# A change to a kernel

A Trainium2 kernel in Tile. Each change is traced through the code before it is run; then its result is given, and at the end why.

## The inputs

From the reference program:

~~~python
D_MODEL = 1024
BATCH = 1
SEQ = 256
DEPTH = 2
HEAD_DIM = D_MODEL // 16
DIL_GROUPS = ((128, 1), (512, 4), (2048, 16))
DIL_HEADS_PER_GROUP = 4
DIL_HEADS = len(DIL_GROUPS) * DIL_HEADS_PER_GROUP
DIL_WIDTH = DIL_HEADS * HEAD_DIM
DIL_OUT = DIL_HEADS_PER_GROUP * HEAD_DIM
DIL_BLOCK = 128
SB_HEADS = 8
SB_WIDTH = SB_HEADS * HEAD_DIM
SB_BLOCK = 128
CONV_CH = D_MODEL // 2
CONV_WIDTH = 31
N_BRANCH = 3
IN_SPLITS = (3 * DIL_WIDTH, 3 * DIL_WIDTH + 3 * SB_WIDTH, 3 * DIL_WIDTH + 3 * SB_WIDTH + 2 * CONV_CH)
IN_COLS = IN_SPLITS[-1] + N_BRANCH * D_MODEL
D_FF = ((8 * D_MODEL // 3 + 127) // 128) * 128
N_EXPERTS = 8
TOP_K = 2
D_FF_EXPERT = D_FF
MOE_BLOCK = 256
N_DENSE = (DEPTH + 1) // 2
N_MOE = DEPTH // 2
EPS = 1e-6
ALIBI_MAX_BIAS = 8.0
kernel_name = 'hybrid_dilated_stickbreak_conformer_moe'
_drawn_inputs = setup_inputs
def setup_inputs(seed: int = 0) -> dict:
    key = jax.random.key(seed)
    ks = jax.random.split(key, 22)
    L = DEPTH
    def nrm(k, shape, scale):
        return jax.random.normal(k, shape, jnp.float32) * scale
    def gain(k, shape):
        return 1.0 + 0.02 * jax.random.normal(k, shape, jnp.float32)
    return {
        'x': nrm(ks[0], (BATCH, SEQ, D_MODEL), 1.0),
        'attn_norm_g': gain(ks[1], (L, D_MODEL)),
        'w_in': nrm(ks[2], (L, D_MODEL, IN_COLS), D_MODEL ** -0.5),
        'q_norm_g': gain(ks[3], (L, HEAD_DIM)),
        'k_norm_g': gain(ks[4], (L, HEAD_DIM)),
        'conv_w': nrm(ks[5], (L, CONV_WIDTH, CONV_CH), CONV_WIDTH ** -0.5),
        'conv_b': nrm(ks[6], (L, CONV_CH), 0.02),
        'conv_norm_g': gain(ks[7], (L, CONV_CH)),
        'conv_norm_b': nrm(ks[8], (L, CONV_CH), 0.02),
        'w_branch_a': nrm(ks[9], (L, DIL_OUT, D_MODEL), DIL_OUT ** -0.5),
        'w_branch_b': nrm(ks[10], (L, SB_WIDTH, D_MODEL), SB_WIDTH ** -0.5),
        'w_branch_c': nrm(ks[11], (L, CONV_CH, D_MODEL), CONV_CH ** -0.5),
        'w_out': nrm(ks[12], (L, D_MODEL, D_MODEL), D_MODEL ** -0.5),
        'ffn_norm_g': gain(ks[13], (L, D_MODEL)),
        'w_ffn_gate': nrm(ks[14], (N_DENSE, D_MODEL, D_FF), D_MODEL ** -0.5),
        'w_ffn_up': nrm(ks[15], (N_DENSE, D_MODEL, D_FF), D_MODEL ** -0.5),
        'w_ffn_down': nrm(ks[16], (N_DENSE, D_FF, D_MODEL), D_FF ** -0.5),
        'w_router': nrm(ks[17], (N_MOE, D_MODEL, N_EXPERTS), D_MODEL ** -0.5),
        'b_router': nrm(ks[18], (N_MOE, N_EXPERTS), 0.01),
        'w_exp_gate': nrm(ks[19], (N_MOE, N_EXPERTS, D_MODEL, D_FF_EXPERT), D_MODEL ** -0.5),
        'w_exp_up': nrm(ks[20], (N_MOE, N_EXPERTS, D_MODEL, D_FF_EXPERT), D_MODEL ** -0.5),
        'w_exp_down': nrm(ks[21], (N_MOE, N_EXPERTS, D_FF_EXPERT, D_MODEL), D_FF_EXPERT ** -0.5),
    }
def setup_inputs(seed=0):
    import zlib
    import numpy as np
    out = dict(_drawn_inputs(seed))
    spreads = {}
    factors = {'q_norm_g': 3.214, 'k_norm_g': 3.967, 'conv_norm_b': 3.302, 'conv_norm_g': 2.882}
    for name, (base, spread) in spreads.items():
        noise = np.random.default_rng([zlib.crc32(name.encode()), seed]).standard_normal(out[name].shape)
        drawn = base * np.exp(spread * noise) if base else spread * noise
        out[name] = jnp.asarray(drawn.astype(out[name].dtype))
    for name, factor in factors.items():
        out[name] = (out[name] * factor).astype(out[name].dtype)
    return out
~~~

## The kernel

This version passes the check below.

~~~python
from contextlib import ExitStack
import concourse.bass as bass
import concourse.tile as tile
from concourse import mybir
from concourse._compat import with_exitstack
F32 = mybir.dt.float32
F32R = mybir.dt.float32r
I32 = mybir.dt.int32
U32 = mybir.dt.uint32
AF = mybir.ActivationFunctionType
ALU = mybir.AluOpType
AX = mybir.AxisListType
P = 128
D = 1024
S = 256
TT = S // P
KT = D // P
L = 2
HD = 64
NG = 3
HPG = 4
NHA = NG * HPG
NHB = 8
CCH = 512
CT = CCH // P
TAPS = 31
DFF = 2816
FT = DFF // P
NE = 8
EPS = 1e-6
RAW_BUFS = 5
PART_BUFS = 4
SLABS = 19
MORE_BUFS = 6
AHEAD = 3
POOL_EVERY = 1000000
MOE_SLABS = 10
CONV_DVE = 2
COL_QK_A = 0
COL_V_A = 1536
COL_Q_B = 2304
COL_K_B = 2816
COL_V_B = 3328
COL_U_VAL = 3840
COL_U_GATE = 4352
COL_GATES = 4864
DIL = (1, 4, 16)
REACH = (128, 512, 2048)
BIG = 1e30
C_ID = 0
C_TRI = C_ID + P
C_ONE = C_TRI + P
C_IOTA = C_ONE + P
C_DIST = C_IOTA + S
C_SBM = C_DIST + NG * S
C_COLS = C_SBM + P
R_AG = 0
R_FG = R_AG + L * KT
R_NG = R_FG + L * KT
R_NB = R_NG + L * CT
R_CB = R_NB + L * CT
R_QG = R_CB + L * CT
R_KG = R_QG + L
R_TAP = R_KG + L
R_WR = R_TAP + L * TAPS * CT
R_BR = R_WR + KT * NE
R_COLS = R_BR + NE
def _constants():
    import numpy as np
    c = np.zeros((P, C_COLS), np.float32)
    c[:, C_ID:C_ID + P] = np.eye(P, dtype=np.float32)
    p = np.arange(P)[:, None]
    k = np.arange(S)[None, :]
    for g in range(NG):
        dist = p + P - k
        ok = (dist >= 0) & (dist % DIL[g] == 0) & (dist <= REACH[g])
        c[:, C_DIST + g * S:C_DIST + (g + 1) * S] = np.where(ok, dist, BIG * 100)
    kk = np.arange(P)[None, :]
    c[:, C_SBM:C_SBM + P] = np.where(kk < p, 0.0, -BIG)
    c[:, C_TRI:C_TRI + P] = (p < kk).astype(np.float32)
    c[:, C_ONE:C_ONE + P] = 1.0
    c[:, C_IOTA:C_IOTA + S] = k
    return c
def _columns(h):
    import numpy as np
    def chan(a):
        return a.reshape(-1, P).T
    parts = [chan(h["attn_norm_g"]), chan(h["ffn_norm_g"]), chan(h["conv_norm_g"]), chan(h["conv_norm_b"]),
             chan(h["conv_b"]), np.concatenate([h["q_norm_g"].T] * 2), np.concatenate([h["k_norm_g"].T] * 2),
             chan(h["conv_w"]),
             h["w_router"][0].reshape(KT, P, NE).transpose(1, 0, 2).reshape(P, KT * NE),
             np.broadcast_to(h["b_router"], (P, NE))]
    return np.ascontiguousarray(np.concatenate(parts, axis=1))
class _Stream:
    UNIT = 1024
    def __init__(self, tc, raw_pool, part_pool, ahead):
        self.tc = tc
        self.nc = tc.nc
        self.raw_pool = raw_pool
        self.part_pool = part_pool
        self.ahead = ahead
        self.plan = []
        self.units = []
        self.raws = {}
        self.more_pool = None
        self.hold = None
        self.pin = 0
        self.turn = -1
        self.made = 0
        self.used = 0
    def raw_tile(self, shape):
        n = RAW_BUFS + (MORE_BUFS if self.more_pool else 0)
        self.turn = (self.turn + 1) % n
        pool = self.raw_pool if self.turn < RAW_BUFS else self.more_pool
        return pool.tile(shape, F32, tag="raw", name="raw")
    def add(self, key, srcs, kn, n):
        ci = len(self.plan)
        self.plan.append((srcs, kn, n))
        ku = self.UNIT // n
        for u in range(kn // ku):
            self.units.append((key, ci, u, ku, n))
    def _make(self):
        nc = self.nc
        key, ci, u, ku, n = self.units[self.made]
        self.made += 1
        srcs, kn, _ = self.plan[ci]
        if ci not in self.raws:
            raw = self.raw_tile([P, kn * n])
            view = raw.rearrange("p (k n) -> p k n", n=n)
            c = 0
            for src in srcs:
                w = src.shape[-1]
                nc.sync.dma_start(view[:, :, c:c + w], src)
                c += w
            self.raws = {ci: raw}
        part = self.raws[ci][:, u * self.UNIT:(u + 1) * self.UNIT]
        hi = self.part_pool.tile([P, self.UNIT], F32R, tag="hi", name="hi")
        lo = self.part_pool.tile([P, self.UNIT], F32R, tag="lo", name="lo")
        ins = [nc.scalar.activation(hi, part, AF.Copy),
               (nc.gpsimd if self.made % POOL_EVERY == 0 else nc.vector).tensor_tensor(
                   lo, part, hi.bitcast(F32), op=ALU.subtract)]
        if self.pin:
            self.pin -= 1
            for i in ins:
                self.tc.keep_in_program_order(i)
        return (key, hi.rearrange("p (k n) -> p k n", n=n), lo.rearrange("p (k n) -> p k n", n=n))
    def start(self):
        self.queue = []
        self._fill()
    def _fill(self):
        while (self.made < len(self.units) and self.made - self.used < self.ahead
               and self.units[self.made][0] != self.hold):
            self.queue.append(self._make())
    def next(self, key):
        if not self.queue:
            self.queue.append(self._make())
        k, hi, lo = self.queue.pop(0)
        assert k == key, (k, key)
        self.used += 1
        self._fill()
        return hi, lo
@with_exitstack
def tile_kernel(ctx, tc, x, w_in, w_branch_a, w_branch_b, w_branch_c, w_out, ffn_norm_g, w_ffn_gate,
                w_ffn_up, w_ffn_down, w_exp_gate, w_exp_up, w_exp_down, columns, consts, out, dbg=None):
    nc = tc.nc
    dbg = dbg or {}
    pe, act, dve, pool = nc.tensor, nc.scalar, nc.vector, nc.gpsimd
    cst = ctx.enter_context(tc.tile_pool(name="cst", bufs=1))
    raw_pool = ctx.enter_context(tc.tile_pool(name="raw", bufs=RAW_BUFS))
    part_pool = ctx.enter_context(tc.tile_pool(name="part", bufs=PART_BUFS))
    hp = ctx.enter_context(tc.tile_pool(name="hp", bufs=1))
    small = ctx.enter_context(tc.tile_pool(name="small", bufs=4))
    dense = ExitStack()
    slab = dense.enter_context(tc.tile_pool(name="slab", bufs=SLABS))
    work = dense.enter_context(tc.tile_pool(name="work", bufs=2))
    ps_mm = ctx.enter_context(tc.tile_pool(name="ps_mm", bufs=4, space=bass.MemoryType.PSUM))
    ps_ax = ctx.enter_context(tc.tile_pool(name="ps_ax", bufs=4, space=bass.MemoryType.PSUM))
    def mm_bank(name):
        return ps_mm.tile([P, 512], F32, tag="mm", name=name)
    def ax_bank(name):
        return ps_ax.tile([P, 512], F32, tag="ax", name=name)
    def T(shape, name, dt=F32):
        return slab.tile(shape, dt, tag="T", name=name)
    def tA(shape, name, dt=F32):
        return work.tile(shape, dt, tag="tA", name=name, bufs=2)
    def tB(shape, name, dt=F32):
        return work.tile(shape, dt, tag="tB", name=name, bufs=4)
    def tC(shape, name, dt=F32):
        return work.tile(shape, dt, tag="tC", name=name, bufs=3)
    def dump(name, ap):
        if name in dbg:
            nc.sync.dma_start(dbg[name], ap)
    con = cst.tile([P, C_DIST], F32, name="con")
    att = work.tile([P, C_COLS - C_DIST], F32, tag="att", name="att", bufs=1)
    cols = cst.tile([P, R_COLS], F32, name="cols")
    xs = [cst.tile([P, D], F32, name=f"x{t}") for t in range(TT)]
    nc.scalar.dma_start(con[:, :P], consts[:, :P])
    for t in range(TT):
        nc.sync.dma_start(xs[t], x[0, t * P:(t + 1) * P, :])
    nc.scalar.dma_start(cols, columns)
    nc.scalar.dma_start(con[:, P:], consts[:, P:C_DIST])
    nc.scalar.dma_start(att, consts[:, C_DIST:])
    ident = con[:, C_ID:C_ID + P]
    ones = con[:, C_ONE:C_ONE + P]
    half = cst.tile([P, 16], F32, name="half")
    pool.memset(half, -0.5)
    zero = cst.tile([P, 1], F32, name="zero")
    pool.memset(zero, 0.0)
    wr = cols[:, R_WR:R_WR + KT * NE].rearrange("p (k e) -> p k e", e=NE)
    brow = cols[:, R_BR:R_BR + NE]
    def col(r):
        return cols[:, r:r + 1]
    ws = _Stream(tc, raw_pool, part_pool, ahead=AHEAD)
    def k_tiles(w, k0, kn, c0, n):
        return w[k0 * P:(k0 + kn) * P, c0:c0 + n].rearrange("(k p) n -> p k n", p=P)
    def plan_proj(key, ws_c0, n):
        kn = 2 * _Stream.UNIT // (n * len(ws_c0))
        for k0 in range(0, KT, kn):
            ws.add(key, [k_tiles(w, k0, kn, c0, n) for w, c0 in ws_c0], kn, n * len(ws_c0))
    def plan_rows(key, w, k):
        for k0 in range(0, k, 2):
            ws.add(key, [k_tiles(w, k0, 2, 0, D)], 2, D)
    def plan_swiglu(key, wg, wu, wd, by_half):
        for c in range(0, DFF - 256, 512):
            plan_proj(key + "_g", [(wg, c)], 512)
            plan_proj(key + "_u", [(wu, c)], 512)
        plan_proj(key + "_gu", [(wg, DFF - 256), (wu, DFF - 256)], 256)
        if by_half:
            for h in range(2):
                for k0 in range(0, FT, 4):
                    kn = min(4, FT - k0)
                    ws.add(key + "_dh", [k_tiles(wd, k0, kn, h * 512, 512)], kn, 512)
        else:
            plan_rows(key + "_d", wd, FT)
    FFC = [(c, min(512, DFF - c)) for c in range(0, DFF, 512)]
    GATE_ORDER = (0, 2, 1)
    for l in range(L):
        for c in range(3):
            plan_proj("qk_a", [(w_in[l], COL_QK_A + 512 * c)], 512)
        plan_proj("v_a", [(w_in[l], COL_V_A)], 512)
        plan_proj("v_a", [(w_in[l], COL_V_A + 512)], 256)
        plan_proj("u_g", [(w_in[l], COL_U_GATE)], 512)
        plan_proj("u_v", [(w_in[l], COL_U_VAL)], 512)
        plan_proj("q_b", [(w_in[l], COL_Q_B)], 512)
        plan_proj("k_b", [(w_in[l], COL_K_B)], 512)
        plan_proj("v_b", [(w_in[l], COL_V_B)], 512)
        for i in GATE_ORDER:
            for c in range(2):
                plan_proj("gate", [(w_in[l], COL_GATES + i * D + c * 512)], 512)
        plan_rows("br", w_branch_a[l], 2)
        plan_rows("br", w_branch_c[l], 4)
        plan_rows("br", w_branch_b[l], 4)
        plan_rows("w_out", w_out[l], 8)
        if l == 0:
            plan_swiglu("f", w_ffn_gate[0], w_ffn_up[0], w_ffn_down[0], False)
    def plan_experts():
        for e in range(NE):
            plan_swiglu("e", w_exp_gate[0, e], w_exp_up[0, e], w_exp_down[0, e], e == NE - 1)
    plan_experts()
    def mm3(dst, ahi, alo, whi, wlo, first, last):
        pe.matmul(dst, ahi, whi, start=first, stop=False)
        pe.matmul(dst, alo, whi, start=False, stop=False)
        pe.matmul(dst, ahi, wlo, start=False, stop=last)
    side = {"pe": [], "conv": [], "rate": 0}
    def later(ticks, fn):
        side["pe"].append([ticks, fn])
    def tick():
        for _ in range(side["rate"]):
            if side["conv"]:
                side["conv"].pop(0)()
        due = [e for e in side["pe"] if e[0] <= 1]
        side["pe"] = [[n - 1, f] for n, f in side["pe"] if n > 1]
        for _, f in due:
            f()
    def flush():
        while side["pe"] or side["conv"]:
            tick()
    def project(key, hhi, hlo, n, banks, w=P, off=0):
        nk = KT
        k = 0
        while k < nk:
            whi, wlo = ws.next(key)
            for j in range(whi.shape[1]):
                for t, b in enumerate(banks):
                    s = slice(off + t * w, off + (t + 1) * w)
                    mm3(b[:, :n], hhi[:, k + j, s], hlo[:, k + j, s], whi[:, j, :], wlo[:, j, :],
                        k + j == 0, k + j == nk - 1)
            k += whi.shape[1]
            tick()
    def row_product(key, nk, lhs, nt, banks, half_major=False):
        k = 0
        while k < nk:
            un = [ws.next(key) for _ in range(2)]
            order = ([(t, h) for h in range(2) for t in range(nt)] if half_major
                     else [(t, h) for t in range(nt) for h in range(2)])
            for t, h in order:
                for j, (whi, wlo) in enumerate(un):
                    ahi, alo = lhs(k + j, t)
                    mm3(banks[t][h], ahi, alo, whi[:, 0, h * 512:(h + 1) * 512],
                        wlo[:, 0, h * 512:(h + 1) * 512], k + j == 0, k + j == nk - 1)
            k += 2
            tick()
    def split_evac(hi, lo, src, scale=None):
        if scale is None:
            act.activation(hi, src, AF.Copy)
            dve.tensor_tensor(lo, src, hi.bitcast(F32), op=ALU.subtract)
        else:
            act.activation(hi, src, AF.Copy, scale=scale)
            dve.scalar_tensor_tensor(lo, src, scale, hi.bitcast(F32), op0=ALU.mult, op1=ALU.subtract)
    def square_sum(rs, t):
        act.activation(T([P, D], "junk"), xs[t], AF.Square, accum_out=rs[:, t:t + 1])
    def rstd_of(rs):
        dve.tensor_scalar(rs, rs, 1.0 / D, EPS, op0=ALU.mult, op1=ALU.add)
        pool.tensor_tensor(rs, rs, half[:, :TT], op=ALU.pow)
    def rms_rstd(name):
        rs = small.tile([P, TT], F32, tag="rstd", name=name, bufs=2)
        for t in range(TT):
            square_sum(rs, t)
        rstd_of(rs)
        return rs
    def gained_transpose(g_row):
        hi = hp.tile([P, KT, S], F32R, tag="hhi", name="hhi")
        lo = hp.tile([P, KT, S], F32R, tag="hlo", name="hlo")
        for kp in range(KT // 2):
            b = ax_bank("xT")
            for j in range(2):
                k = 2 * kp + j
                for t in range(TT):
                    pe.transpose(b[:, j * S + t * P:j * S + (t + 1) * P], xs[t][:, k * P:(k + 1) * P], ident)
            for j in range(2):
                k = 2 * kp + j
                split_evac(hi[:, k, :], lo[:, k, :], b[:, j * S:(j + 1) * S], col(g_row + k))
        return hi, lo
    def head_T(nat, name, scale):
        tl = T([P, 4, S], name)
        for pp in range(2):
            b = ax_bank("hT")
            for j in range(2):
                c = 2 * pp + j
                for t in range(TT):
                    pe.transpose(b[:, j * S + t * P:j * S + (t + 1) * P], nat[:, t, c * P:(c + 1) * P], ident)
            for j in range(2):
                c = 2 * pp + j
                sc = scale(c)
                src = b[:, j * S:(j + 1) * S]
                if sc is None:
                    act.activation(tl[:, c, :], src, AF.Copy)
                else:
                    act.activation(tl[:, c, :], src, AF.Copy, scale=sc)
        return tl
    def natural(banks, rs, n, name):
        tl = T([P, TT, n], name)
        for t in range(TT):
            act.activation(tl[:, t, :], banks[t][:, :n], AF.Copy, scale=rs[:, t:t + 1])
        return tl
    def mixer(l):
        hhi, hlo = gained_transpose(R_AG + l * KT)
        rs = rms_rstd("rs")
        qg = cst.tile([P, 1], F32, name=f"qg{l}")
        dve.tensor_scalar(qg, col(R_QG + l), 1.0 / 8.0, None, op0=ALU.mult)
        kg = col(R_KG + l)
        qkT = [None] * 3
        for c in range(3):
            bk = [mm_bank("qk") for _ in range(TT)]
            project("qk_a", hhi, hlo, 512, bk)
            nat = natural(bk, rs, 512, "qkn")
            sq = T([P, TT, 512], "qksq")
            ss = small.tile([P, TT, 8], F32, tag="qkss", name="qkss")
            for t in range(TT):
                dve.tensor_tensor(sq[:, t, :], nat[:, t, :], nat[:, t, :], op=ALU.mult)
                dve.tensor_reduce(ss[:, t, :], sq[:, t, :].rearrange("p (h c) -> p h c", c=HD),
                                  axis=AX.X, op=ALU.add)
            dve.tensor_scalar(ss, ss, 1.0 / HD, EPS, op0=ALU.mult, op1=ALU.add)
            ssf = ss.rearrange("p t h -> p (t h)")
            pool.tensor_tensor(ssf, ssf, half[:, :TT * 8], op=ALU.pow)
            for t in range(TT):
                v = nat[:, t, :].rearrange("p (h c) -> p h c", c=HD)
                dve.tensor_tensor(v, v, ss[:, t, :].unsqueeze(2).to_broadcast([P, 8, HD]), op=ALU.mult)
            def qk_T(c=c, nat=nat):
                qkT[c] = head_T(nat, "qkT", lambda j: qg if 4 * c + j < NHA // 2 else kg)
            later(5, qk_T)
        va = []
        for n in (512, 256):
            bk = [mm_bank("va") for _ in range(TT)]
            project("v_a", hhi, hlo, n, bk)
            va.append(natural(bk, rs, n, "va"))
        def qk_head(which, h):
            pi = which * (NHA // 2) + h // 2
            return qkT[pi // 4][(h % 2) * HD:(h % 2 + 1) * HD, pi % 4, :]
        def v_head(h, t):
            return va[0][:, t, h * HD:(h + 1) * HD] if h < 8 else va[1][:, t, (h - 8) * HD:(h - 7) * HD]
        def dilated(j0, qt):
            nk = (qt + 1) * P
            per = 2 if qt else 3
            scs = [tA([P, NG, nk], "sc") for _ in range(2)]
            for g0 in range(0, NG, per):
                gs = range(g0, min(NG, g0 + per))
                bs = [ax_bank("sps") for _ in range(2)]
                for g in gs:
                    for e in range(2):
                        h = g * HPG + j0 + e
                        pe.matmul(bs[e][:, (g - g0) * nk:(g - g0 + 1) * nk],
                                  qk_head(0, h)[:, qt * P:(qt + 1) * P], qk_head(1, h)[:, :nk],
                                  start=True, stop=True)
                for e in range(2):
                    for g in gs:
                        h = g * HPG + j0 + e
                        slope = 2.0 ** (-8.0 * (h + 1) / NHA)
                        dist = att[:, (g + 1) * S - nk:(g + 1) * S]
                        dve.scalar_tensor_tensor(scs[e][:, g, :], dist, -slope,
                                                 bs[e][:, (g - g0) * nk:(g - g0 + 1) * nk],
                                                 op0=ALU.mult, op1=ALU.add)
            for e in range(2):
                nm = small.tile([P, 1], F32, tag="nm", name="nm")
                dve.tensor_reduce(nm, scs[e].rearrange("p g k -> p (g k)"), axis=AX.X, op=ALU.max, negate=True)
                den = small.tile([P, 1], F32, tag="den", name="den")
                act.activation(scs[e], scs[e], AF.Exp, bias=nm, accum_out=den)
                dve.reciprocal(den, den)
                dve.tensor_scalar(scs[e], scs[e], den, None, op0=ALU.mult)
            later(2, lambda: dilated_pT(j0, qt, scs))
        pts = {}
        def dilated_pT(j0, qt, scs):
            for e in range(2):
                if qt == 0:
                    pts[e, 0] = T([P, NG, S], "pt0")
                else:
                    pts[e, 1] = tB([P, NG, P], "pt1")
                for kt in range(qt + 1):
                    b = ax_bank("pT")
                    for g in range(NG):
                        pe.transpose(b[:, g * P:(g + 1) * P], scs[e][:, g, kt * P:(kt + 1) * P], ident)
                    dst = pts[e, 1] if kt else pts[e, 0][:, :, qt * P:(qt + 1) * P]
                    act.copy(dst, b[:, :NG * P].rearrange("p (g q) -> p g q", q=P))
            if qt == 1:
                got = dict(pts)
                later(1, lambda: dilated_pv(j0, got))
        oaT = [tC([P, 2, S], "oaThi", F32R), tC([P, 2, S], "oaTlo", F32R)]
        def dilated_pv(j0, pts):
            o = ax_bank("pv")
            for g in range(NG):
                for kt in range(2):
                    for e in range(2):
                        pe.matmul(o[e * HD:(e + 1) * HD, kt * P:S], v_head(g * HPG + j0 + e, kt),
                                  pts[e, kt][:, g, :], start=g == 0 and kt == 0, stop=g == NG - 1 and kt == 1)
            split_evac(oaT[0][:, j0 // 2, :], oaT[1][:, j0 // 2, :], o[:, :S])
        for i in range(4):
            later(2 + 3 * i, lambda i=i: dilated(2 * (i // 2), i % 2))
        bk = [mm_bank("ug") for _ in range(TT)]
        project("u_g", hhi, hlo, 512, bk)
        ug = T([P, TT, 512], "ug")
        for t in range(TT):
            act.activation(ug[:, t, :], bk[t], AF.Sigmoid, scale=rs[:, t:t + 1])
        bk = [mm_bank("uv") for _ in range(TT)]
        project("u_v", hhi, hlo, 512, bk)
        for t in range(TT):
            dve.scalar_tensor_tensor(ug[:, t, :], bk[t], rs[:, t:t + 1], ug[:, t, :],
                                     op0=ALU.mult, op1=ALU.mult)
        uT = T([P, CT, S], "uT")
        acc = T([P, CT, S], "acc")
        def u_transpose():
            for cp in range(CT // 2):
                b = ax_bank("uTp")
                for j in range(2):
                    for t in range(TT):
                        c = 2 * cp + j
                        pe.transpose(b[:, j * S + t * P:j * S + (t + 1) * P], ug[:, t, c * P:(c + 1) * P], ident)
                act.activation(uT[:, 2 * cp:2 * cp + 2, :], b.rearrange("p (c s) -> p c s", s=S), AF.Copy)
        def conv_tap(c, t):
            w = col(R_TAP + (l * TAPS + t) * CT + c)
            lag = TAPS - 1 - t
            if lag == 0:
                dve.tensor_scalar(acc[:, c, :], uT[:, c, :], w, col(R_CB + l * CT + c),
                                  op0=ALU.mult, op1=ALU.add)
            elif c < CONV_DVE:
                dve.scalar_tensor_tensor(acc[:, c, lag:], uT[:, c, :S - lag], w, acc[:, c, lag:],
                                         op0=ALU.mult, op1=ALU.add)
            else:
                tm = work.tile([P, S], F32, tag="tap", name="tap", bufs=4)
                act.activation(tm[:, :S - lag], uT[:, c, :S - lag], AF.Copy, scale=w)
                pool.tensor_tensor(acc[:, c, lag:], acc[:, c, lag:], tm[:, :S - lag], op=ALU.add)
        def conv_start():
            u_transpose()
            for t in range(TAPS - 1, -1, -1):
                for c in range(CT):
                    side["conv"].append(lambda c=c, t=t: conv_tap(c, t))
            side["conv"].append(lambda: later(2, conv_out))
        side["rate"] = 6
        later(1, conv_start)
        qb = [None] * 2
        for which, (key, sc) in enumerate((("q_b", 1.0 / 8.0), ("k_b", None))):
            bk = [mm_bank(key) for _ in range(TT)]
            project(key, hhi, hlo, 512, bk)
            nat = natural(bk, rs, 512, "qbn")
            def qb_T(which=which, nat=nat, sc=sc):
                qb[which] = head_T(nat, "qbT", lambda c: sc)
            later(2, qb_T)
        bk = [mm_bank("vb") for _ in range(TT)]
        project("v_b", hhi, hlo, 512, bk)
        vb = natural(bk, rs, 512, "vb")
        def stick(qt, h0):
            nk = (qt + 1) * P
            nh = 512 // nk
            zs = [ax_bank("z") for _ in range(2)]
            for i in range(nh):
                for e in range(2):
                    ps = slice(e * HD, (e + 1) * HD)
                    c = h0 // 2 + i
                    pe.matmul(zs[e][:, i * nk:(i + 1) * nk], qb[0][ps, c, qt * P:(qt + 1) * P],
                              qb[1][ps, c, :nk], start=True, stop=True)
            sgs = [stick_weights(qt, zs[e]) for e in range(2)]
            later(2, lambda: stick_T(qt, h0, sgs))
        def stick_weights(qt, z):
            nk = (qt + 1) * P
            nh = 512 // nk
            z3 = z.rearrange("p (h k) -> p h k", k=nk)
            zd = z3[:, :, nk - P:]
            mask = att[:, C_SBM - C_DIST:].unsqueeze(1).to_broadcast([P, nh, P])
            dve.tensor_tensor(zd, zd, mask, op=ALU.add)
            kp = tA([P, nh, nk + 1], "kp")
            sg = tB([P, nh, nk], "sg")
            pool.memset(kp[:, :, nk:nk + 1], 1.0)
            act.activation(kp[:, :, :nk], z3, AF.Sigmoid, scale=-1.0)
            act.activation(sg, z3, AF.Sigmoid)
            for i in range(nh):
                dve.tensor_tensor_scan(kp[:, i, :nk][:, ::-1], kp[:, i, :nk][:, ::-1],
                                       zero.to_broadcast([P, nk]), 1.0, op0=ALU.mult, op1=ALU.add)
            dve.tensor_tensor(sg, sg, kp[:, :, 1:], op=ALU.mult)
            return sg
        aTs = {}
        def stick_T(qt, h0, sgs):
            nh = 512 // ((qt + 1) * P)
            for e in range(2):
                if qt == 0:
                    aTs[e, 0] = T([P, nh, S], "aT0")
                else:
                    aTs[e, 1] = tB([P, nh, P], "aT1")
                b = ax_bank("aT")
                for kt in range(qt + 1):
                    for i in range(nh):
                        o = (kt * nh + i) * P
                        pe.transpose(b[:, o:o + P], sgs[e][:, i, kt * P:(kt + 1) * P], ident)
                for kt in range(qt + 1):
                    src = b[:, kt * nh * P:(kt + 1) * nh * P].rearrange("p (h q) -> p h q", q=P)
                    act.copy(aTs[e, 1] if kt else aTs[e, 0][:, h0 // 2:h0 // 2 + nh, qt * P:(qt + 1) * P], src)
            if qt == 1:
                got = dict(aTs)
                later(1, lambda: stick_pv(h0, got))
        obT = [T([P, 4, S], "obThi", F32R), T([P, 4, S], "obTlo", F32R)]
        def stick_pv(h0, aTs):
            o = ax_bank("obp")
            c = h0 // 2
            for i in range(2):
                for kt in range(2):
                    for e in range(2):
                        h = h0 + 2 * i + e
                        pe.matmul(o[e * HD:(e + 1) * HD, i * S + kt * P:(i + 1) * S],
                                  vb[:, kt, h * HD:(h + 1) * HD],
                                  aTs[e, 1][:, i, :] if kt else aTs[e, 0][:, c + i, :],
                                  start=kt == 0, stop=kt == 1)
            split_evac(obT[0][:, c:c + 2, :], obT[1][:, c:c + 2, :], o.rearrange("p (c q) -> p c q", q=S))
        def conv_out():
            cn = T([P, TT, CCH], "cn")
            for t in range(TT):
                b = ax_bank("cT")
                for c in range(CT):
                    pe.transpose(b[:, c * P:(c + 1) * P], acc[:, c, t * P:(t + 1) * P], ident)
                st = small.tile([P, 6], F32, tag="bst", name="bst")
                mv = small.tile([P, 2], F32, tag="bmv", name="bmv")
                dve.bn_stats(st, b)
                dve.bn_aggr(mv, st)
                rc = small.tile([P, 1], F32, tag="brc", name="brc")
                dve.tensor_scalar(rc, mv[:, 1:2], EPS, None, op0=ALU.add)
                pool.tensor_tensor(rc, rc, half[:, :1], op=ALU.pow)
                dve.tensor_scalar(cn[:, t, :], b, mv[:, 0:1], rc, op0=ALU.subtract, op1=ALU.mult)
            oc = T([P, CT, S], "oc")
            for cp in range(CT // 2):
                b = ax_bank("cTb")
                for j in range(2):
                    c = 2 * cp + j
                    for t in range(TT):
                        pe.transpose(b[:, j * S + t * P:j * S + (t + 1) * P], cn[:, t, c * P:(c + 1) * P],
                                     ident)
                for j in range(2):
                    c = 2 * cp + j
                    act.activation(oc[:, c, :], b[:, j * S:(j + 1) * S], AF.Silu,
                                   scale=col(R_NG + l * CT + c), bias=col(R_NB + l * CT + c))
            hi = T([P, CT, S], "ochi", F32R)
            lo = T([P, CT, S], "oclo", F32R)
            split_evac(hi, lo, oc)
            ocT.extend((hi, lo))
        ocT = []
        for i, job in enumerate(((0, 0), (1, 0), (1, 4))):
            later(2 + 3 * i, lambda job=job: stick(*job))
        gates = {}
        for i in GATE_ORDER:
            for c in range(2):
                bk = [mm_bank("gt") for _ in range(TT)]
                project("gate", hhi, hlo, 512, bk)
                sgt = T([P, TT, 512], "sgt")
                for t in range(TT):
                    act.activation(sgt[:, t, :], bk[t], AF.Sigmoid, scale=rs[:, t:t + 1])
                gates[i, c] = sgt
        flush()
        mg = [T([P, D], f"mg{t}") for t in range(TT)]
        for i, (br, nk) in enumerate(((oaT, 2), (ocT, 4), (obT, 4))):
            gi = GATE_ORDER[i]
            bank = ax_bank if i == 1 else mm_bank
            bk = [[bank("br") for _ in range(2)] for _ in range(TT)]
            row_product("br", nk, lambda k, t: (br[0][:, k, t * P:(t + 1) * P], br[1][:, k, t * P:(t + 1) * P]),
                        TT, bk, half_major=True)
            for h in range(2):
                for t in range(TT):
                    m = mg[t][:, h * 512:(h + 1) * 512]
                    g = gates[gi, h][:, t, :]
                    if i == 0:
                        dve.tensor_tensor(m, g, bk[t][h], op=ALU.mult)
                    else:
                        dve.tensor_tensor(g, g, bk[t][h], op=ALU.mult)
                        dve.tensor_tensor(m, m, g, op=ALU.add)
        for t in range(TT):
            dump(f"mg{l}{t}", mg[t])
        mhi = hp.tile([P, KT, S], F32R, tag="hhi", name="mhi")
        mlo = hp.tile([P, KT, S], F32R, tag="hlo", name="mlo")
        for kp in range(KT // 2):
            b = mm_bank("mT")
            for j in range(2):
                k = 2 * kp + j
                for t in range(TT):
                    pe.transpose(b[:, j * S + t * P:j * S + (t + 1) * P], mg[t][:, k * P:(k + 1) * P], ident)
            sl = slice(2 * kp, 2 * kp + 2)
            split_evac(mhi[:, sl, :], mlo[:, sl, :], b.rearrange("p (c s) -> p c s", s=S))
        bk = [[ax_bank("wo") for _ in range(2)] for _ in range(TT)]
        if l == L - 1:
            ws.hold = "e_g"
        row_product("w_out", KT, lambda k, t: (mhi[:, k, t * P:(t + 1) * P], mlo[:, k, t * P:(t + 1) * P]),
                    TT, bk)
        add_residual(bk)
    def add_residual(bk):
        for t in range(TT):
            for h in range(2):
                xh = xs[t][:, h * 512:(h + 1) * 512]
                dve.tensor_tensor(xh, xh, bk[t][h], op=ALU.add)
    def ffn():
        hhi, hlo = gained_transpose(R_FG)
        rs = rms_rstd("rsf")
        aT = {}
        def turn(c0, a):
            nf = a.shape[-1] // P
            hi = T([P, nf, S], "fhi", F32R)
            lo = T([P, nf, S], "flo", F32R)
            for fp in range(nf // 2):
                b = ax_bank("faT")
                for j in range(2):
                    f = 2 * fp + j
                    for t in range(TT):
                        pe.transpose(b[:, j * S + t * P:j * S + (t + 1) * P], a[:, t, f * P:(f + 1) * P], ident)
                sl = slice(2 * fp, 2 * fp + 2)
                split_evac(hi[:, sl, :], lo[:, sl, :], b.rearrange("p (c s) -> p c s", s=S))
            aT[c0 // 512] = (hi, lo)
        for c0, n in FFC:
            bg = [mm_bank("fg") for _ in range(TT)]
            project("f_g" if n == 512 else "f_gu", hhi, hlo, 512, bg)
            a = T([P, TT, n], "fa")
            for t in range(TT):
                act.activation(a[:, t, :], bg[t][:, :n], AF.Silu, scale=rs[:, t:t + 1])
            bu = [mm_bank("fu") for _ in range(TT)] if n == 512 else [b[:, n:] for b in bg]
            if n == 512:
                project("f_u", hhi, hlo, 512, bu)
            for t in range(TT):
                dve.scalar_tensor_tensor(a[:, t, :], bu[t][:, :n], rs[:, t:t + 1], a[:, t, :],
                                         op0=ALU.mult, op1=ALU.mult)
            later(1, lambda c0=c0, a=a: turn(c0, a))
        later(1, lambda: None)
        bk = [[mm_bank("fd") for _ in range(2)] for _ in range(TT)]
        tick()
        row_product("f_d", FT, lambda k, t: (aT[k // 4][0][:, k % 4, t * P:(t + 1) * P],
                                             aT[k // 4][1][:, k % 4, t * P:(t + 1) * P]), TT, bk)
        add_residual(bk)
    def moe_weights():
        grow = T([P, D], "grow")
        nc.gpsimd.dma_start(grow, ffn_norm_g[1].partition_broadcast(P))
        wrg = cst.tile([P, KT, NE], F32, name="wrg")
        dve.tensor_tensor(wrg, wr, cols[:, R_FG + KT:R_FG + 2 * KT].unsqueeze(2).to_broadcast([P, KT, NE]),
                          op=ALU.mult)
        return grow, wrg
    def moe():
        grow, wrg = moe_weights()
        hhi = hp.tile([P, TT, D], F32R, tag="hhi", name="mhhi")
        hlo = hp.tile([P, TT, D], F32R, tag="hlo", name="mhlo")
        rs = small.tile([P, TT], F32, tag="rstd", name="rsm", bufs=2)
        hns, lgs = [], []
        for t in range(TT):
            hn = T([P, D], "hn")
            pool.tensor_tensor(hn, xs[t], grow, op=ALU.mult)
            hns.append(hn)
        xTs = []
        for t in range(TT):
            square_sum(rs, t)
            tl = T([P, KT, P], "xTf")
            for q in range(2):
                b = ax_bank("xTr")
                for j in range(4):
                    k = 4 * q + j
                    pe.transpose(b[:, j * P:(j + 1) * P], xs[t][:, k * P:(k + 1) * P], ident)
                (act.copy if q else dve.tensor_copy)(tl[:, 4 * q:4 * q + 4, :].rearrange("p k s -> p (k s)"), b)
            xTs.append(tl)
        rstd_of(rs)
        for t in range(TT):
            b = ax_bank("lg")
            for k in range(KT):
                pe.matmul(b[:, :NE], xTs[t][:, k, :], wrg[:, k, :], start=k == 0, stop=k == KT - 1)
            lgs.append(b)
        for t in range(TT):
            tc.keep_in_program_order(act.activation(hhi[:, t, :], hns[t], AF.Copy))
        for t in range(TT):
            pool.tensor_tensor(hlo[:, t, :], hns[t], hhi[:, t, :].bitcast(F32), op=ALU.subtract)
        sels, picks = [], []
        for t in range(TT):
            lg = small.tile([P, NE], F32, tag="lg", name="lg")
            dve.scalar_tensor_tensor(lg, lgs[t][:, :NE], rs[:, t:t + 1], brow, op0=ALU.mult, op1=ALU.add)
            top = small.tile([P, 8], F32, tag="top", name="top")
            idx = small.tile([P, 8], U32, tag="idx", name="idx")
            dve.max(top, lg)
            dve.max_index(idx, top, lg)
            fi = small.tile([P, 2], F32, tag="fi", name="fi")
            dve.tensor_copy(fi, idx[:, :2])
            s1 = small.tile([P, NE], F32, tag="s1", name="s1")
            sel = cst.tile([P, NE], F32, name=f"sel{t}")
            io = con[:, C_IOTA:C_IOTA + NE]
            dve.tensor_scalar(s1, io, fi[:, 0:1], None, op0=ALU.is_equal)
            dve.scalar_tensor_tensor(sel, io, fi[:, 1:2], s1, op0=ALU.is_equal, op1=ALU.add)
            sels.append(sel)
            picks.append((top, s1))
        slots = []
        for t in range(TT):
            b = ax_bank("rk")
            pe.matmul(b[:, :NE], con[:, C_TRI:C_TRI + P], sels[t], start=True, stop=t == 0)
            if t == 1:
                pe.matmul(b[:, :NE], ones, sels[0], start=False, stop=True)
            sl = cst.tile([P, NE], F32, name=f"slot{t}")
            dve.tensor_scalar(sl, sels[t], -4096.0, 4096.0, op0=ALU.mult, op1=ALU.add)
            dve.tensor_tensor(sl, sl, b[:, :NE], op=ALU.add)
            slots.append(sl)
        def weigh():
            gs = []
            for t in range(TT):
                top, s1 = picks[t]
                gt = small.tile([P, 2], F32, tag="gt", name="gt")
                ng = small.tile([P, 1], F32, tag="ng", name="ng")
                dve.tensor_scalar(ng, top[:, 0:1], -1.0, None, op0=ALU.mult)
                act.activation(gt[:, 1:2], top[:, 1:2], AF.Exp, bias=ng)
                dve.tensor_scalar(gt[:, 0:1], gt[:, 1:2], 1.0, None, op0=ALU.add)
                dve.reciprocal(gt[:, 0:1], gt[:, 0:1])
                dve.tensor_tensor(gt[:, 1:2], gt[:, 1:2], gt[:, 0:1], op=ALU.mult)
                s2 = small.tile([P, NE], F32, tag="s2", name="s2")
                dve.tensor_tensor(s2, sels[t], s1, op=ALU.subtract)
                g = cst.tile([P, NE], F32, name=f"g{t}")
                dve.tensor_scalar(g, s1, gt[:, 0:1], None, op0=ALU.mult)
                dve.scalar_tensor_tensor(g, s2, gt[:, 1:2], g, op0=ALU.mult, op1=ALU.add)
                gs.append(g)
            return gs
        def gather(e0, s0):
            pm = work.tile([P, TT, 2, P], F32R, tag="pm", name="pm", bufs=2)
            for t in range(TT):
                for i in range(2):
                    dve.tensor_scalar(pm[:, t, i, :], con[:, C_IOTA + s0:C_IOTA + s0 + P],
                                      slots[t][:, e0 + i:e0 + i + 1], None, op0=ALU.is_equal)
            xg = [[T([P, KT, P], f"xg{i}{q}", F32R) for q in range(2)]
                  for i in range(2)]
            for kp in range(KT // 2):
                for q, src in enumerate((hhi, hlo)):
                    b = ax_bank("xgp")
                    for j in range(2):
                        k = 2 * kp + j
                        for t in range(TT):
                            pe.matmul(b[:, j * S:(j + 1) * S], src[:, t, k * P:(k + 1) * P],
                                      pm[:, t, :, :].rearrange("p i s -> p (i s)"),
                                      start=t == 0, stop=t == TT - 1)
                    bv = b.rearrange("p (j i s) -> p j i s", j=2, i=2)
                    for i in range(2):
                        (dve.tensor_copy if i else act.copy)(xg[i][q][:, 2 * kp:2 * kp + 2, :], bv[:, :, i, :])
            pts = []
            for i in range(2):
                b = ax_bank("pmT")
                for t in range(TT):
                    pe.transpose(b[:, t * P:(t + 1) * P], pm[:, t, i, :].bitcast(F32), ident)
                pt = work.tile([P, S], F32R, tag="pmt", name="pmt", bufs=4)
                act.activation(pt, b[:, :S], AF.Copy)
                pts.append(pt)
            rss = []
            for i in range(2):
                b = ax_bank("rss")
                for t in range(TT):
                    pe.matmul(b[:, 0:1], pm[:, t, i, :].bitcast(F32), rs[:, t:t + 1], start=t == 0,
                              stop=t == TT - 1)
                r1 = small.tile([P, 1], F32, tag="rss", name="rss")
                dve.tensor_copy(r1, b[:, 0:1])
                rss.append(r1)
            return xg, pts, rss
        def scatter(e, pt, yhi, ylo, h):
            sl = slice(h * 512, (h + 1) * 512)
            for t in range(TT):
                b = ax_bank("sc")
                pe.matmul(b, pt[:, t * P:(t + 1) * P], yhi[:, sl], start=True, stop=False)
                pe.matmul(b, pt[:, t * P:(t + 1) * P], ylo[:, sl], start=False, stop=True)
                dve.scalar_tensor_tensor(xs[t][:, sl], b, gs[t][:, e:e + 1], xs[t][:, sl],
                                         op0=ALU.mult, op1=ALU.add)
                if e == NE - 1:
                    nc.sync.dma_start(out[0, t * P:(t + 1) * P, sl], xs[t][:, sl])
        def expert(e, xg, pt, r1, beside):
            aT = {}
            def turn(c0, a):
                nf = a.shape[-1] // P
                b = ax_bank("eaT")
                for f in range(nf):
                    pe.transpose(b[:, f * P:(f + 1) * P], a[:, f * P:(f + 1) * P], ident)
                hl = T([P, 2, nf, P], "ehl", F32R)
                split_evac(hl[:, 0], hl[:, 1], b[:, :nf * P].rearrange("p (f s) -> p f s", s=P))
                aT[c0 // 512] = hl
            for c0, n in FFC:
                bg = mm_bank("eg")
                project("e_g" if n == 512 else "e_gu", xg[0], xg[1], 512, [bg])
                a = work.tile([P, n], F32, tag="ea", name="ea", bufs=3)
                act.activation(a, bg[:, :n], AF.Silu, scale=r1)
                bu = bg[:, n:]
                if n == 512:
                    bu = mm_bank("eu")
                    project("e_u", xg[0], xg[1], 512, [bu])
                dve.scalar_tensor_tensor(a, bu[:, :n], r1, a, op0=ALU.mult, op1=ALU.mult)
                later(1, lambda c0=c0, a=a: turn(c0, a))
            nxt = beside()
            tick()
            yhi = T([P, D], "yhi", F32R)
            ylo = T([P, D], "ylo", F32R)
            def y_half(h, bank):
                sl = slice(h * 512, (h + 1) * 512)
                split_evac(yhi[:, sl], ylo[:, sl], bank)
                scatter(e, pt, yhi, ylo, h)
            if e < NE - 1:
                bk = [[mm_bank("ed") for _ in range(2)]]
                row_product("e_d", FT, lambda k, t: (aT[k // 4][:, 0, k % 4, :], aT[k // 4][:, 1, k % 4, :]),
                            1, bk)
                for h in range(2):
                    later(1, lambda h=h: y_half(h, bk[0][h]))
            else:
                for h in range(2):
                    b = mm_bank("ed")
                    for k in range(0, FT, 2):
                        whi, wlo = ws.next("e_dh")
                        for j in range(2):
                            hl = aT[(k + j) // 4]
                            mm3(b, hl[:, 0, (k + j) % 4, :], hl[:, 1, (k + j) % 4, :], whi[:, j, :], wlo[:, j, :],
                                k + j == 0, k + j == FT - 1)
                        tick()
                    later(1, lambda h=h, b=b: y_half(h, b))
                tick()
            return nxt
        gs = []
        def all_experts(s0, got):
            for e in range(NE):
                xg, pts, rss = got
                more = e % 2 and e + 1 < NE
                nxt = expert(e, xg[e % 2], pts[e % 2], rss[e % 2], lambda: gather(e + 1, s0) if more else None)
                got = nxt or got
        first = gather(0, 0)
        ws.hold = None
        ws.pin = PART_BUFS
        gs.extend(weigh())
        b = ax_bank("cnt")
        for t in range(TT):
            pe.matmul(b[:, :NE], ones, sels[t], start=t == 0, stop=t == TT - 1)
        top = small.tile([P, 1], F32, tag="cnt", name="cnt", bufs=1)
        dve.tensor_reduce(top, b[:, :NE], axis=AX.X, op=ALU.max)
        cnt = small.tile([P, 1], I32, tag="cnti", name="cnti", bufs=1)
        dve.tensor_copy(cnt, top)
        all_experts(0, first)
        most = nc.values_load(cnt[0:1, 0:1], min_val=0, max_val=S)
        with tc.If(most > P):
            plan_experts()
            all_experts(P, gather(0, P))
    ws.start()
    for l in range(L):
        mixer(l)
        for t in range(TT):
            dump(f"xm{l}{t}", xs[t])
        if l == 0:
            ffn()
            for t in range(TT):
                dump(f"xf{t}", xs[t])
        else:
            dense.close()
            slab = ctx.enter_context(tc.tile_pool(name="slab2", bufs=MOE_SLABS))
            work = ctx.enter_context(tc.tile_pool(name="work2", bufs=2))
            ws.more_pool = ctx.enter_context(tc.tile_pool(name="more", bufs=MORE_BUFS))
            moe()
_INS = ["x", "w_in", "w_branch_a", "w_branch_b", "w_branch_c", "w_out", "ffn_norm_g", "w_ffn_gate",
        "w_ffn_up", "w_ffn_down", "w_exp_gate", "w_exp_up", "w_exp_down"]
_OUTS = [((1, S, D), "float32")]
def _arrays(inputs):
    import numpy as np
    full = {name: np.asarray(a) for name, a in inputs.items()}
    host = {name: np.ascontiguousarray(full[name]) for name in _INS}
    host["columns"] = _columns(full)
    host["consts"] = _constants()
    return host
def kernel(**inputs):
    import numpy as np
    import concourse.bacc as bacc
    from concourse.bass_utils import run_bass_kernel_spmd
    nc = bacc.Bacc("TRN2", target_bir_lowering=False, num_devices=1)
    arrays, args = {}, []
    host = _arrays(inputs)
    for name, a in host.items():
        arrays[f"in_{name}_dram"] = a
        args.append(nc.dram_tensor(f"in_{name}_dram", a.shape, mybir.dt.from_np(a.dtype),
                                   kind="ExternalInput").ap())
    for i, (shape, dt) in enumerate(_OUTS):
        args.append(nc.dram_tensor(f"out_{i}_dram", shape, mybir.dt.from_np(np.dtype(dt)),
                                   kind="ExternalOutput").ap())
    with tile.TileContext(nc) as tc:
        tile_kernel(tc, *args)
    r = run_bass_kernel_spmd(nc, [arrays], core_ids=[0])
    return r.results[0]["out_0_dram"]
~~~

## The check

Each version is built for the chip and then run in the instruction-level simulator with its race detector on. The run must end, and the outputs must be finite and agree with the reference within bounds. A version can fail by a data race, a semaphore race, a deadlock, NaN or inf, wrong values, a read of memory that it has not written, or a refusal by the build. The simulator fills memory that was never written with NaN and refuses most reads of bytes that still belong to an earlier tile. Tile gives a tile its slot at its first write; tiles of one tag take their slots in the order in which the code first writes them, while other ready work may be reordered; a deadlock over slots is found when the kernel is built.

## Change 1, to the kernel above

~~~diff
--- before.py
+++ after.py
@@ -35,7 +35,7 @@
 AHEAD = 3
 POOL_EVERY = 1000000
 MOE_SLABS = 10
-CONV_DVE = 2
+CONV_DVE = 1
 COL_QK_A = 0
 COL_V_A = 1536
 COL_Q_B = 2304
@@ -417,7 +417,7 @@
                 act.activation(scs[e], scs[e], AF.Exp, bias=nm, accum_out=den)
                 dve.reciprocal(den, den)
                 dve.tensor_scalar(scs[e], scs[e], den, None, op0=ALU.mult)
-            later(2, lambda: dilated_pT(j0, qt, scs))
+            later(3, lambda: dilated_pT(j0, qt, scs))
         pts = {}
         def dilated_pT(j0, qt, scs):
             for e in range(2):
@@ -508,7 +508,7 @@
                     pe.matmul(zs[e][:, i * nk:(i + 1) * nk], qb[0][ps, c, qt * P:(qt + 1) * P],
                               qb[1][ps, c, :nk], start=True, stop=True)
             sgs = [stick_weights(qt, zs[e]) for e in range(2)]
-            later(2, lambda: stick_T(qt, h0, sgs))
+            later(3, lambda: stick_T(qt, h0, sgs))
         def stick_weights(qt, z):
             nk = (qt + 1) * P
             nh = 512 // nk
~~~

### Trace

1. Hunks.
 - `CONV_DVE = 2` becomes 1: channel tile c=1 of the convolution moves from the fused DVE op to the ACT product into a `tap` tile (bufs=4) plus a GpSimd add into `acc`.
 - `later(2, ... dilated_pT ...)` becomes 3: the reads of `scs` (tag `tA`, bufs=2) come one tick later, along with `pT` banks (tag `ax`, bufs=4) and the `pt0`/`pt1` tiles.
 - `later(2, ... stick_T ...)` becomes 3: the reads of `sgs` (tag `tB`, bufs=4) come one tick later, along with the `aT` banks.

2. CONV_DVE. For c=1, lag>0 now runs `act.activation(tm[:, :S - lag], uT[:, c, :S - lag], AF.Copy, scale=w)` and then `pool.tensor_tensor(acc[:, c, lag:], acc[:, c, lag:], tm[:, :S - lag], op=ALU.add)`. Does any byte go unwritten? The first trip, t=30, has lag 0, and `dve.tensor_scalar(acc[:, c, :], ...)` writes all 256 columns. The middle trip, t=15, has lag 15: 241 columns of `tm` are written and 241 read. The last, t=0, has lag 30: 226 and 226. Every operand is in SBUF, so GpSimd may take them. Each `tap` tile has one reader, the add just behind it, so four slots rotate freely. The sum is the same. This hunk closes.

3. Tick arithmetic for the dilated jobs. `later(2 + 3 * i, lambda i=i: dilated(2 * (i // 2), i % 2))` queues counts 2, 5, 8, 11 for (0,0), (0,1), (2,0), (2,1). In `tick`, the remaining entries are decremented in list order before the due functions run, so an entry made by a due function is appended at the tail with its full count.
 - Tick 2: `dilated(0,0)` runs, and `dilated(0,1)` stands at 3. The new entry `dilated_pT(0,0)` is appended at 3, behind it.
 - Ticks 3 and 4 bring both to 1.
 - Tick 5: both are due, and `dilated(0,1)` is first in the list.
 With the old count of 2 the transpose was due at tick 4, ahead of the next job. The code order of the two is now reversed.

4. Does the reversal matter for `tA`? `scs = [tA([P, NG, nk], "sc") for _ in range(2)]` takes both slots per job. After `dilated(0,0)` both hold its probabilities, whose last readers are `pe.transpose(b[:, g * P:(g + 1) * P], scs[e][:, g, kt * P:(kt + 1) * P], ident)` in `dilated_pT(0,0)`. The first `scs` write of `dilated(0,1)`, the `dve.scalar_tensor_tensor(scs[e][:, g, :], ...)`, therefore needs a slot that only this transpose frees. Work that is ready may be reordered, so the question is whether the transpose can be pulled ahead.

5. The transpose writes a fresh `b = ax_bank("pT")`, and tiles of one tag are first written in code order. For `dilated(0,1)`, qt=1, nk=256, per=2:
 - g0=0 takes g=0,1 and `bs = [ax_bank("sps") for _ in range(2)]`, which is banks 1 and 2.
 - g0=2 takes g=2 and two more, which is banks 3 and 4.
 All four are first written by matmuls, and they fill the `ax` tag's four slots. Their only readers are the DVE ops that write the new `scs`. The `pT` bank is the fifth in code order.

6. Can any of the four be released early? Banks 1 and 3 are read into `scs[0]`, banks 2 and 4 into `scs[1]`. Both destinations are new tiles waiting for `tA` slots. So no bank frees until an `scs` slot frees; that slot frees only on the `pT` transpose; and the transpose needs a bank behind those four. The cycle closes: `pT` bank → `sps` release → DVE write → `tA` slot → `pT` transpose. Reordering ready work does not help, because the `pT` bank cannot be first written ahead of the `sps` banks.

7. A check that tick 5 really comes with both pending. Each 512-wide projection has units of 2 k-tiles, so 4 ticks. `u_g` gives ticks 1–4, and the first unit of `u_v` gives tick 5. Nothing flushes between them. The `qk_T` entries carry no `scs` readers. The cycle is therefore met in layer 0, in the second dilated job.

8. The stick hunk. Jobs at 2, 5, 8 reverse the same way: `stick(1,0)` runs before `stick_T(0,0)`. Here `kp` (tag `tA`) is finished inside `stick_weights` by `dve.tensor_tensor(sg, sg, kp[:, :, 1:], op=ALU.mult)`, so it holds nothing over. The `sg` tiles number 2+2=4 against four `tB` slots, and `stick_T(0,0)` writes `T` tiles, so its transposes free two. At tick 8 `stick(1,4)` takes those two; `stick_T(1,0)` then transposes each `sgs[e]` into PSUM before `act.copy` first writes `aT1`, so that slot frees in time. The z banks are two per job, leaving room. No second cycle shows in this hunk.

9. Weighing. The convolution change and the stick delay hold up. The dilated delay makes a slot cycle over `tA` (2) and `ax` (4) that does not depend on the schedule, and nothing runs before the build meets it. Data stay protected, so a race or wrong values would not come first. The forecast is a deadlock over slots, found when the kernel is built.

Verdict before the run: it deadlocks (chance of passing: 4 in 100).

### Result

The version deadlocked.

~~~text
DeadlockException: Deadlock detected!
Tile sc_711 (needed by I-719, InstTensorScalarPtr from kernel.py::410) is waiting for a slot of tag 'tA' of pool 'work' (bufs=2); all of that tag's slots are held by sc_628, sc_629.
Tile pT_742 (needed by I-743, InstMatmult from kernel.py::431) is waiting for a slot of tag 'ax' of pool 'ps_ax' (bufs=4); all of that tag's slots are held by sps_713, sps_714, sps_723, sps_724.
Tile vb_1224 (needed by I-1230, InstMatmult from kernel.py::261) is waiting for a slot of tag 'mm' of pool 'ps_mm' (bufs=4); all of that tag's slots are held by k_b_1039, k_b_1040, q_b_859, q_b_860.
Tile hi_1260 (needed by I-1262, InstActivation from kernel.py::139) is waiting for a slot of tag 'hi' (without tag= or offset=, a tile's tag is its name) of pool 'part' (bufs=4); all of that tag's slots are held by hi_1075, hi_1142, hi_1191, hi_1226.
Tile raw_1675 (needed by I-1676, InstDMACopy from kernel.py::133) is waiting for a slot of tag 'raw' (without tag= or offset=, a tile's tag is its name) of pool 'raw' (bufs=5); all of that tag's slots are held by raw_1258, raw_1337, raw_1408, raw_1504, raw_1611.
If the tiles on a line above must be live at the same time, raise bufs= for their tag or give some of them another tag.
  line 920, in kernel: with tile.TileContext(nc) as tc:
~~~

## Trying a fix

Steps 3 to 6 found it: sc_711 waits in tA for sc_628 and sc_629, and pT_742 waits in ax behind sps_713, sps_714, sps_723 and sps_724. Spacing the dilated jobs by four ticks restores transpose-first order and keeps the delay of three.

~~~diff
--- before.py
+++ after.py
@@ -445,5 +445,5 @@
             split_evac(oaT[0][:, j0 // 2, :], oaT[1][:, j0 // 2, :], o[:, :S])
         for i in range(4):
-            later(2 + 3 * i, lambda i=i: dilated(2 * (i // 2), i % 2))
+            later(2 + 4 * i, lambda i=i: dilated(2 * (i // 2), i % 2))
         bk = [mm_bank("ug") for _ in range(TT)]
         project("u_g", hhi, hlo, 512, bk)
~~~

Jobs fall at ticks 2, 6, 10 and 14, transposes at 5, 9, 13 and 17, so each pair frees its tA slots first. The last product runs at 18, before the first stick job at 22. Tiles of qkT, va and pt0 live a little longer, about 11 of 19 T slots at tick 14. No buffer grows. The reversed stick order fits its four tB slots, so a hidden second cycle is unlikely. Chance of passing: 92 in 100.

The patched version passed the check.

The pass confirms that four-tick spacing removes the slot cycle with the rest of the change in place; it tests neither the convolution hunk nor the stick delay alone, and the patched version was not run on a chip. The patch cures the fault for the check. It gives up the old spacing: later dilated jobs come one, two and three ticks later. Raising `bufs=2` in `tA` is another place, its space uncounted.

## Why change 1 failed

The rule comes from the stated check: a tile gets its slot at its first write, in code order within a tag. A deferred reader that frees slots must therefore not need a bank placed behind banks that fill their tag and whose release waits for those same slots. Before the change, `later(2, lambda: dilated_pT(j0, qt, scs))` protected these lines: it put each transpose one tick ahead of the next dilated job.

On a chip. The build stops while the instructions are being ordered, so no program exists and nothing reaches a chip.

The trace in hindsight. The forecast was right, by the right cause. Steps 3 to 6 decided it, and they hold: tick 5 for both entries, and the transpose's bank placed behind the four of the next job.

The failing build bears out step 6's view that reordering frees no bank. The patched version keeps the convolution hunk and the reversed stick order and passes, which agrees with steps 2 and 8, though neither hunk was run alone.

To carry over. When a change delays a deferred reader, compare its due tick and list position with the next job that rewrites the same tag. If that job now comes first in code, count whether the tiles it holds while it waits, such as its PSUM banks, use up the slots that the delayed reader's own output needs.
